# A change to a kernel

A Trainium2 kernel in Tile. Each change is traced through the code before it is run; then its result is given, and at the end why.

## The reference

~~~python
import numpy as np
def setup_inputs():
    B, S, N, D = (16, 4096, 2048, 512)
    return {'x': np.random.randn(B, S, D).astype(np.float32), 'indices': np.sort(np.stack([np.random.choice(S, N, replace=False) for _ in range(B)]), axis=1).astype(np.int64), 'w': np.random.randn(D, D).astype(np.float32)}
def reference(x, indices, w):
    B, S, D = x.shape
    N = indices.shape[1]
    b_idx = np.arange(B)[:, None]
    gathered = x[b_idx, indices, :].copy()
    cs = np.cumsum(gathered, axis=1)
    return np.matmul(cs, w).astype(np.float32)
import numpy as _np_drawn
_drawn = setup_inputs
def setup_inputs():
    _np_drawn.random.seed(137565180)
    return _drawn()
~~~

## The kernel

This version passes the check below.

~~~python
from contextlib import ExitStack
import concourse.bass as bass
import concourse.tile as tile
from concourse import bass_utils, mybir
from concourse._compat import with_exitstack
P = 128
FP32 = mybir.dt.float32
FP16 = mybir.dt.float16
U32 = mybir.dt.uint32
class Lane:
    def __init__(self, eng):
        self.eng = eng
        self.seen = {}
    def need(self, sem, value):
        if value > 0 and self.seen.get(sem.num, 0) < value:
            self.eng.wait_ge(sem, value)
            self.seen[sem.num] = value
@with_exitstack
def kernel_body(
    ctx: ExitStack,
    tc: tile.TileContext,
    x: bass.AP,
    indices: bass.AP,
    w: bass.AP,
    out: bass.AP,
):
    nc = tc.nc
    B, S, D = x.shape
    N = indices.shape[1]
    R = 2
    Q = P // R
    DC = D // P
    NT = N // P
    T = B * NT
    G = T // R
    GB = NT // R
    KI = T // P
    FIRST = 2 * R
    NG = 16
    NH = 4
    NA = 4
    NB = 2
    NC = 4
    NO = 8
    LOOP = 4
    AH = 2
    assert D == 512 and N % (R * P) == 0 and T % P == 0
    x_flat = x.rearrange("b s d -> (b s) d")
    const = ctx.enter_context(tc.tile_pool(name="const", bufs=1))
    ps = ctx.enter_context(tc.tile_pool(name="ps", bufs=1, space=bass.MemoryType.PSUM))
    idx_first = const.tile([P, FIRST, 2], U32)
    idx64 = const.tile([P, KI, 2 * P], U32)
    idxf = const.tile([P, KI, P], FP32)
    idxg = const.tile([P, KI, P], U32)
    w32 = const.tile([P, DC, D], FP32)
    w16 = const.tile([P, DC, D], FP16)
    ut = const.tile([P, R, Q], FP16)
    ident = const.tile([P, P], FP32)
    zeros = const.tile([P, D], FP16)
    spare = const.tile([P, 1], FP16)
    g32 = [const.tile([P, R, D], FP32, name=f"g32_{i}") for i in range(NG // R)]
    g16 = [const.tile([P, R, D], FP16, name=f"g16_{i}") for i in range(NH)]
    cst = [const.tile([P, DC, R, P], FP16, name=f"cst{i}") for i in range(NC)]
    ob = [const.tile([P, R, D], FP32, name=f"ob{i}") for i in range(NO)]
    pa = [ps.tile([P, DC, R, Q], FP32, name=f"pa{i}") for i in range(NA)]
    pb = [ps.tile([P, R, D], FP32, name=f"pb{i}") for i in range(NB)]
    ctx.enter_context(tc.tile_critical(no_gpsimd_drain=True))
    def sem(name):
        return tc.alloc_semaphore(name)
    s_z, s_ut, s_wc, s_if, s_pt, s_prep, s_c0, s_c1 = (
        sem(f"s_{n}") for n in ("z", "ut", "wc", "if", "pt", "prep", "c0", "c1")
    )
    s_first = [sem(f"s_first{k}") for k in range(2)]
    s_w = [sem(f"s_w{c}") for c in range(DC)]
    s_idx = [sem(f"s_idx{k}") for k in range(KI)]
    s_el = [sem(f"s_el{j}") for j in range(R)]
    s_ol = [sem(f"s_ol{j}") for j in range(R)]
    s_g = [sem(f"s_g{i}") for i in range(NG)]
    s_o = [sem(f"s_o{i}") for i in range(NO)]
    s_c = sem("s_c")
    s_a = sem("s_a")
    s_d = sem("s_d")
    s_b = sem("s_b")
    s_e = sem("s_e")
    pool, pe, dve, act, sp = (
        Lane(e) for e in (nc.gpsimd, nc.tensor, nc.vector, nc.scalar, nc.sync)
    )
    def gather(t):
        g, r = divmod(t, R)
        if g >= NG // R:
            pool.need(s_c0, R)
            pool.need(s_c, g - NG // R)
        if t < FIRST:
            pool.need(s_first[g], 16)
            ap = idx_first[:, t, 0:1]
        else:
            pool.need(s_prep, t // P + 1)
            ap = idxg[:, t // P, t % P : t % P + 1]
        nc.gpsimd.indirect_dma_start(
            out=g32[g % (NG // R)][:, r, :],
            out_offset=None,
            in_=x_flat,
            in_offset=bass.IndirectOffsetOnAxis(ap=ap, axis=0),
            element_offset=(t // NT) * S * D,
        ).then_inc(s_g[t % NG], 16)
    def cast(g):
        for t in range(R * g, R * g + R):
            act.need(s_g[t % NG], 16 * (t // NG + 1))
        act.need(s_a, R * (g - NH + 1))
        nc.scalar.copy(out=g16[g % NH][:], in_=g32[g % (NG // R)][:]).then_inc(s_c, 1)
    def cast_tile(t, done):
        g, r = divmod(t, R)
        act.need(s_g[t % NG], 16 * (t // NG + 1))
        act.need(s_a, R * (g - NH + 1))
        nc.scalar.copy(out=g16[g % NH][:, r], in_=g32[g % (NG // R)][:, r]).then_inc(done, 1)
    def sums(t, first=0):
        g, r = divmod(t, R)
        if isinstance(first, int):
            if g in (0, G - 1):
                pe.need(s_c1 if g else s_c0, r + 1)
            else:
                pe.need(s_c, g)
            pe.need(s_ut, 4)
            pe.need(s_d, t - NA + 1)
        elif r == 0:
            nc.tensor.wait_ge(s_c, first + g)
        for c in range(DC):
            mm = nc.tensor.matmul(
                out=pa[t % NA][:, c],
                lhsT=g16[g % NH][:, r, c * P : (c + 1) * P],
                rhs=ut[:],
                start=(c == 0),
                stop=(c == DC - 1),
            )
        mm.then_inc(s_a, 1)
    def carry(t):
        g, r = divmod(t, R)
        dve.need(s_b, R * (g - NC + 1))
        dve.need(s_a, t + 1)
        dst = cst[g % NC][:, :, :, r * Q : (r + 1) * Q]
        if t % NT == 0:
            nc.vector.tensor_copy(out=dst, in_=pa[t % NA][:]).then_inc(s_d, 1)
            return
        e = (r - 1) % R
        last = cst[(t - 1) // R % NC][:, :, R - 1, e * Q + Q - 1 : e * Q + Q]
        dve.need(s_d, t)
        nc.vector.tensor_tensor(
            out=dst,
            in0=pa[t % NA][:],
            in1=last.unsqueeze(2).broadcast_to([P, DC, R, Q]),
            op=mybir.AluOpType.add,
        ).then_inc(s_d, 1)
    def project(g, j, first=0):
        if isinstance(first, int):
            pe.need(s_wc, DC)
            pe.need(s_d, R * (g + 1))
            pe.need(s_e, g - NB + 1)
        elif j == 0:
            nc.tensor.wait_ge(s_d, R * first + R * (g + 1))
            nc.tensor.wait_ge(s_e, first + (g - NB + 1))
        for c in range(DC):
            mm = nc.tensor.matmul(
                out=pb[g % NB][:, j],
                lhsT=cst[g % NC][:, c, j, :],
                rhs=w16[:, c, :],
                start=(c == 0),
                stop=(c == DC - 1),
            )
        mm.then_inc(s_b, 1)
    def drain(g):
        act.need(s_o[g % NO], 16 * (g // NO))
        act.need(s_b, R * (g + 1))
        nc.scalar.copy(out=ob[g % NO][:], in_=pb[g % NB][:]).then_inc(s_e, 1)
    def store(g):
        b, h = divmod(g, GB)
        dst = out[b, h * R * P : (h + 1) * R * P, :].rearrange("(p j) d -> p j d", j=R)
        sp.need(s_e, g + 1)
        nc.sync.dma_start(out=dst, in_=ob[g % NO][:]).then_inc(s_o[g % NO], 16)
    def drain_last(j, lane, copy):
        g = G - 1
        lane.need(s_o[g % NO], 16 * (g // NO))
        lane.need(s_b, R * g + j + 1)
        copy(out=ob[g % NO][:, j], in_=pb[g % NB][:, j]).then_inc(s_el[j], 1)
    def store_last():
        b, h = divmod(G - 1, GB)
        dst = out[b, h * R * P : (h + 1) * R * P, :].rearrange("(p j) d -> p j d", j=R)
        for j in range(R):
            sp.need(s_el[j], 1)
            nc.sync.dma_start(out=dst[:, j], in_=ob[(G - 1) % NO][:, j]).then_inc(s_ol[j], 16)
    with nc.allow_non_contiguous_dma(reason="a few indices, one per partition"):
        for k, eng in enumerate((nc.sync, nc.scalar)):
            t = k * R
            eng.dma_start(
                out=idx_first[:, t : t + R, :],
                in_=indices[0, t * P : (t + R) * P]
                .bitcast(U32)
                .rearrange("(t p w) -> p t w", p=P, w=2),
            ).then_inc(s_first[k], 16)
    idx_rows = indices.bitcast(U32).rearrange("b (t q) -> (b t) q", q=2 * P)
    for k in range(KI):
        nc.sync.dma_start(
            out=idx64[:, k, :], in_=idx_rows[k * P : (k + 1) * P, :]
        ).then_inc(s_idx[k], 16)
    for c in range(DC):
        nc.sync.dma_start(out=w32[:, c, :], in_=w[c * P : (c + 1) * P, :]).then_inc(s_w[c], 16)
    for g in range(G - 1):
        store(g)
    store_last()
    for g in range(G - NO, G - 1):
        sp.need(s_o[g % NO], 16 * (g // NO + 1))
    for j in range(R):
        sp.need(s_ol[j], 16)
    nc.gpsimd.memset(ident[:], 1.0).then_inc(s_ut, 1)
    nc.gpsimd.memset(ut[:], 1.0).then_inc(s_ut, 1)
    pool.need(s_ut, 2)
    nc.gpsimd.affine_select(
        out=ident[:],
        in_=ident[:],
        compare_op=mybir.AluOpType.is_equal,
        fill=0.0,
        base=0,
        pattern=[[-1, P]],
        channel_multiplier=1,
    ).then_inc(s_ut, 1)
    nc.gpsimd.affine_select(
        out=ut[:],
        in_=ut[:],
        compare_op=mybir.AluOpType.is_ge,
        fill=0.0,
        base=0,
        pattern=[[1, R], [R, Q]],
        channel_multiplier=-1,
    ).then_inc(s_ut, 1)
    for t in range(T):
        gather(t)
    nc.gpsimd.drain()
    def busy(n):
        pe.need(s_z, 1)
        for _ in range(n):
            nc.tensor.matmul(
                out=pb[NB - 1][:, R - 1], lhsT=zeros[:, :P], rhs=zeros[:], start=True, stop=True
            )
    nc.vector.memset(zeros[:], 0.0).then_inc(s_z, 1)
    for k in range(KI):
        dve.need(s_idx[k], 16)
        nc.vector.tensor_copy(out=idxf[:, k, :], in_=idx64[:, k, 0::2]).then_inc(s_if, 1)
    busy(9)
    for k in range(KI):
        pe.need(s_ut, 3)
        pe.need(s_if, k + 1)
        nc.tensor.transpose(
            out=pb[k % NB][:, 0, :P], in_=idxf[:, k, :], identity=ident[:]
        ).then_inc(s_pt, 1)
    busy(10)
    for k in range(KI):
        dve.need(s_pt, k + 1)
        nc.vector.tensor_copy(out=idxg[:, k, :], in_=pb[k % NB][:, 0, :P]).then_inc(s_prep, 1)
    for c in range(DC // 2, DC):
        dve.need(s_w[c], 16)
        nc.vector.tensor_copy(out=w16[:, c, :], in_=w32[:, c, :]).then_inc(s_wc, 1)
    for t in range(T):
        carry(t)
    drain_last(0, dve, nc.vector.tensor_copy)
    def step(g, first=0):
        for j in range(R):
            project(g, j, first)
            if not isinstance(first, int) or g + AH < G:
                sums(R * (g + AH) + j, first)
    for t in range(R):
        sums(t)
    pe.need(s_prep, KI)
    for j in range(R):
        project(0, j)
        sums(R + j)
    for t in range(2 * R, R * (AH + 1)):
        sums(t)
    for g in range(1, LOOP):
        step(g)
    with nc.tensor.Fori(LOOP, G - LOOP, LOOP) as first:
        for g in range(LOOP):
            step(g, first)
    for g in range(G - LOOP, G - AH - 1):
        step(g)
    project(G - 3, 0)
    project(G - 3, 1)
    sums(T - 2)
    project(G - 2, 0)
    sums(T - 1)
    project(G - 2, 1)
    project(G - 1, 0)
    project(G - 1, 1)
    act.need(s_z, 1)
    nc.scalar.copy(out=spare[:], in_=zeros[:, :1])
    for c in range(DC // 2):
        act.need(s_w[c], 16)
        nc.scalar.copy(out=w16[:, c, :], in_=w32[:, c, :]).then_inc(s_wc, 1)
    for t in range(R):
        cast_tile(t, s_c0)
    for g in range(1, AH + 1):
        cast(g)
    for g in range(G - 1):
        if g + AH + 1 < G - 1:
            cast(g + AH + 1)
        elif g + AH + 1 == G - 1:
            for t in range(T - R, T):
                cast_tile(t, s_c1)
        drain(g)
    drain_last(1, act, nc.scalar.copy)
_INS = ['x', 'indices', 'w']
_OUTS = [((16, 2048, 512), 'float32')]
def kernel(**inputs):
    import numpy as _np
    import concourse.bacc as _bacc
    import concourse.tile as _tile
    from concourse import mybir as _mybir
    from concourse.bass_utils import run_bass_kernel_spmd as _run
    nc = _bacc.Bacc("TRN2", target_bir_lowering=False, num_devices=1)
    arrays, args = {}, []
    for name in _INS:
        a = _np.ascontiguousarray(inputs[name])
        if a.dtype.kind in "iu":
            a = a.astype(_np.int64)
        arrays[f"in_{name}_dram"] = a
        args.append(nc.dram_tensor(f"in_{name}_dram", a.shape, _mybir.dt.from_np(a.dtype), kind="ExternalInput").ap())
    for i, (shape, dtype) in enumerate(_OUTS):
        dt = _mybir.dt.from_np(_np.dtype(dtype))
        args.append(nc.dram_tensor(f"out_{i}_dram", shape, dt, kind="ExternalOutput").ap())
    with _tile.TileContext(nc) as tc:
        kernel_body(tc, *args)
    r = _run(nc, [arrays], core_ids=[0])
    got = tuple(r.results[0][f"out_{i}_dram"] for i in range(len(_OUTS)))
    return got[0]
~~~

## The check

Each version is built for the chip and then run in the instruction-level simulator with its race detector on. The run must end, and the outputs must be finite and agree with the reference within bounds. A version can fail by a data race, a semaphore race, a deadlock, NaN or inf, wrong values, a read of memory that it has not written, or a refusal by the build. The simulator fills memory that was never written with NaN and refuses most reads of bytes that still belong to an earlier tile. Tile gives a tile its slot at its first write; tiles of one tag take their slots in the order in which the code first writes them, while other ready work may be reordered; a deadlock over slots is found when the kernel is built.

## Change 1, to the kernel above

~~~diff
--- before.py
+++ after.py
@@ -42,7 +42,6 @@
     NB = 2
     NC = 4
     NO = 8
-    LOOP = 4
     AH = 2
     assert D == 512 and N % (R * P) == 0 and T % P == 0
     x_flat = x.rearrange("b s d -> (b s) d")
@@ -106,24 +105,18 @@
     def cast(g):
         for t in range(R * g, R * g + R):
             act.need(s_g[t % NG], 16 * (t // NG + 1))
-        act.need(s_a, R * (g - NH + 1))
         nc.scalar.copy(out=g16[g % NH][:], in_=g32[g % (NG // R)][:]).then_inc(s_c, 1)
     def cast_tile(t, done):
         g, r = divmod(t, R)
         act.need(s_g[t % NG], 16 * (t // NG + 1))
-        act.need(s_a, R * (g - NH + 1))
         nc.scalar.copy(out=g16[g % NH][:, r], in_=g32[g % (NG // R)][:, r]).then_inc(done, 1)
-    def sums(t, first=0):
+    def sums(t):
         g, r = divmod(t, R)
-        if isinstance(first, int):
-            if g in (0, G - 1):
-                pe.need(s_c1 if g else s_c0, r + 1)
-            else:
-                pe.need(s_c, g)
-            pe.need(s_ut, 4)
-            pe.need(s_d, t - NA + 1)
-        elif r == 0:
-            nc.tensor.wait_ge(s_c, first + g)
+        if g in (0, G - 1):
+            pe.need(s_c1 if g else s_c0, r + 1)
+        else:
+            pe.need(s_c, g)
+        pe.need(s_d, t - NA + 1)
         for c in range(DC):
             mm = nc.tensor.matmul(
                 out=pa[t % NA][:, c],
@@ -135,7 +128,6 @@
         mm.then_inc(s_a, 1)
     def carry(t):
         g, r = divmod(t, R)
-        dve.need(s_b, R * (g - NC + 1))
         dve.need(s_a, t + 1)
         dst = cst[g % NC][:, :, :, r * Q : (r + 1) * Q]
         if t % NT == 0:
@@ -150,14 +142,8 @@
             in1=last.unsqueeze(2).broadcast_to([P, DC, R, Q]),
             op=mybir.AluOpType.add,
         ).then_inc(s_d, 1)
-    def project(g, j, first=0):
-        if isinstance(first, int):
-            pe.need(s_wc, DC)
-            pe.need(s_d, R * (g + 1))
-            pe.need(s_e, g - NB + 1)
-        elif j == 0:
-            nc.tensor.wait_ge(s_d, R * first + R * (g + 1))
-            nc.tensor.wait_ge(s_e, first + (g - NB + 1))
+    def project(g, j):
+        pe.need(s_d, min(R * (g + 1) + j, T))
         for c in range(DC):
             mm = nc.tensor.matmul(
                 out=pb[g % NB][:, j],
@@ -166,10 +152,10 @@
                 start=(c == 0),
                 stop=(c == DC - 1),
             )
-        mm.then_inc(s_b, 1)
+        if j == R - 1 or g == G - 1:
+            mm.then_inc(s_b, 1)
     def drain(g):
-        act.need(s_o[g % NO], 16 * (g // NO))
-        act.need(s_b, R * (g + 1))
+        act.need(s_b, g + 1)
         nc.scalar.copy(out=ob[g % NO][:], in_=pb[g % NB][:]).then_inc(s_e, 1)
     def store(g):
         b, h = divmod(g, GB)
@@ -179,7 +165,7 @@
     def drain_last(j, lane, copy):
         g = G - 1
         lane.need(s_o[g % NO], 16 * (g // NO))
-        lane.need(s_b, R * g + j + 1)
+        lane.need(s_b, g + j + 1)
         copy(out=ob[g % NO][:, j], in_=pb[g % NB][:, j]).then_inc(s_el[j], 1)
     def store_last():
         b, h = divmod(G - 1, GB)
@@ -251,7 +237,7 @@
         nc.tensor.transpose(
             out=pb[k % NB][:, 0, :P], in_=idxf[:, k, :], identity=ident[:]
         ).then_inc(s_pt, 1)
-    busy(10)
+    busy(5)
     for k in range(KI):
         dve.need(s_pt, k + 1)
         nc.vector.tensor_copy(out=idxg[:, k, :], in_=pb[k % NB][:, 0, :P]).then_inc(s_prep, 1)
@@ -261,32 +247,29 @@
     for t in range(T):
         carry(t)
     drain_last(0, dve, nc.vector.tensor_copy)
-    def step(g, first=0):
-        for j in range(R):
-            project(g, j, first)
-            if not isinstance(first, int) or g + AH < G:
-                sums(R * (g + AH) + j, first)
+    pe.need(s_ut, 4)
     for t in range(R):
         sums(t)
     pe.need(s_prep, KI)
+    pe.need(s_wc, DC)
     for j in range(R):
         project(0, j)
         sums(R + j)
     for t in range(2 * R, R * (AH + 1)):
         sums(t)
-    for g in range(1, LOOP):
-        step(g)
-    with nc.tensor.Fori(LOOP, G - LOOP, LOOP) as first:
-        for g in range(LOOP):
-            step(g, first)
-    for g in range(G - LOOP, G - AH - 1):
-        step(g)
+    for g in range(1, G - AH - 1):
+        for j in range(R):
+            sums(R * (g + AH) + j)
+            project(g, j)
+    pe.need(s_e, G - NB - 2)
     project(G - 3, 0)
     project(G - 3, 1)
     sums(T - 2)
+    pe.need(s_e, G - NB - 1)
     project(G - 2, 0)
     sums(T - 1)
     project(G - 2, 1)
+    pe.need(s_e, G - NB)
     project(G - 1, 0)
     project(G - 1, 1)
     act.need(s_z, 1)
@@ -299,6 +282,7 @@
     for g in range(1, AH + 1):
         cast(g)
     for g in range(G - 1):
+        act.need(s_o[g % NO], 16 * (g // NO))
         if g + AH + 1 < G - 1:
             cast(g + AH + 1)
         elif g + AH + 1 == G - 1:
~~~

### Trace

1. The hunks in order.
 - `LOOP` goes.
 - `cast` and `cast_tile` lose their `s_a` waits (buffers `g16`).
 - `sums` loses its register form and its `s_ut` wait.
 - `carry` loses its `s_b` wait (buffers `cst`).
 - `project` loses its `s_wc` and `s_e` waits (banks `pb`), and its `s_d` target becomes `min(R * (g + 1) + j, T)`.
 - `s_b` is raised once per group, and twice for the last group; `drain` and `drain_last` take new targets.
 - `busy(10)` becomes `busy(5)`.
 - The PE program is unrolled, with `sums` before `project` in each step. `s_ut`, `s_wc` and three `s_e` waits are placed by hand.
 - The `s_o` wait moves ahead of the cast in the ACT loop.

2. Constants: R=2, NT=16, T=256, G=128, KI=2, NH=4, NA=4, NB=2, NC=4, NO=8, AH=2. Each `pa` is 4·2·64·4 = 2048 bytes, one bank. Each `pb` is 4096 bytes, two banks. In total 4 + 4 = 8 banks, as before.

3. Can a cast overwrite `g16` while matmuls still read it? cast(h) needs the sums of group h-4 finished. Casts 0 to 3 reuse nothing. In the ACT loop, trip g runs cast(g+3) and then drain(g).
 - At g=1, cast(4) writes `g16[0]` after drain(0) waited for `s_b` ≥ 1. That increment is on project(0,1), which follows sums(0) and sums(1) on PE.
 - At g=60, cast(63) writes `g16[3]` after drain(59) waited for `s_b` ≥ 60, on project(59,1). By then sums of groups up to 61 were issued earlier, and group 59 is the one needed.
 - At g=124, cast_tile(254) and cast_tile(255) write `g16[3]`, last used by group 123. drain(123) waited for `s_b` ≥ 124, from project(123,1), which follows sums of group 125.

 The Trainium skill's PSUM page states that matmuls start and complete in program order, so the later increment covers the earlier reads. Closed by `act.need(s_b, g + 1)`.

4. Can `carry` overwrite `cst` under a projection? carry in group h needs project(h-4) finished. It waits `dve.need(s_a, t + 1)`.
 - carry(8) writes `cst[0]` and waits for sums(8), issued in step g=2 after project(1,1), hence after project(0,1).
 - Generally sums(2h) sits in step h-2, after project(h-3,1).
 - carry(254) waits for sums(254), issued after project(125,1); project(123) is needed.

 The chain through `s_a` closes it. The carried column still has `dve.need(s_d, t)` for its same-engine read.

5. Are the `pa` banks protected? sums(t) keeps `pe.need(s_d, t - NA + 1)`. sums(4) waits for 1, so carry(0) has read `pa[0]`; sums(255) needs 252, already met. The wait is now explicit on every trip. `start=(c == 0)` still clears one whole bank at the first matmul only, so the other column ranges overwrite into clear bits.

6. Can `project` write a `pb` bank that ACT is still draining? This is a bank collision if it happens, since the `s_e` wait is gone from the steady loop. project(g) needs drain(g-2). Step g first runs sums(2(g+2)), which waits `pe.need(s_c, g)` with group g+2, so `s_c` ≥ g+2.
 - g=1: `pb[1]` was used by busy, by a transpose and by DVE's index copy. The first two are on PE; `pe.need(s_prep, KI)` covers the copy.
 - g=2: sums(8) waits for `s_c` ≥ 4, raised by cast(4) in ACT trip 1, which follows drain(0). project(2) needs drain(0).
 - g=60: sums(124) waits for 62; cast(62) is in ACT trip 59 after drain(58), the one needed.
 - g=124: sums(252) waits for 126; cast(126) is in ACT trip 123 after drain(122), the one needed.

 Does cast completion imply drain completion? The skill says the ScalarE queue is strict FIFO, and the engine executes one stream with the increment attached to the instruction. A later ACT instruction's completion therefore follows the earlier one's. The swap of `sums` ahead of `project` makes this chain tight: with the old order, project(g,0) would have had only group g+1's wait. The swap is present, so no gap is found.

7. The tail, where `project(125)` comes ahead of `sums(254)`, so no such chain stands before it. Before project(125): `s_e` ≥ 128-2-2 = 124, so drains 0 to 123; drain(123) is needed. Before project(126): ≥ 125, drain(124). Before project(127): ≥ 126, drain(125). All three match exactly.

8. Does the new `s_d` target lock PE against DVE? project(g,1) waits for 2g+3, so carry(2g+2), which needs sums(2g+2).
 - g=0: the target is 3; the order is project(0,0), sums(2), project(0,1), so sums(2) is already issued.
 - g=1: the target is 5, sums(4) is issued in the block before the loop.
 - g=124: 251, sums(250) issued in step 123.
 - g=125: 253, sums(252) issued in step 124.
 - g=126: 255, sums(254) issued.
 - g=127: min(257,256) = 256, sums(255) issued.

 carry waits only on `s_a` and `s_d`, so nothing loops back. For data, j=0 already waits for 2g+2, both halves of the group.

9. Can PE and ACT lock? sums(2(g+2)) needs cast(g+2), behind drain(g-2), which needs `s_b` ≥ g-1 from project(g-2,1), issued before. At the end, sums(254) needs cast_tile(254), behind drain(123), which needs project(123). `s_e` ≥ 125 needs drain(124), which needs project(124), issued. The early `s_o` wait in trip g asks for store(g-8), which needs `s_e` ≥ g-7, from a drain in an earlier trip. Gathers for a cast need casts eight groups back. No cycle.

10. Counts of `s_b`: groups 0 to 126 give 127, then project(127,0) makes 128 and project(127,1) 129. `drain_last` waits for g+j+1 = 128 and 129. For drain(g), the increment on j=1 also covers j=0. The DVE copy of `pb[1][:, 0]` meets PE writing `pb[1][:, 1]`, a different bank.

11. Remaining places. `pe.need(s_ut, 4)` precedes sums(0), and on PE only `sums` reads `ut`. `pe.need(s_wc, DC)` precedes project(0,0), the first reader of `w16`. `busy(5)` only shortens filler. `s_o` keeps one ordered writer: drain(g) still follows its wait in the same trip, so `ob` is safe and store(g) cannot overlap store(g-8) on that semaphore. `s_g` reuse still passes through `s_c0` and `s_c`. The unrolled Fori trips name the same tiles as before; no operand changes engine or memory.

12. Every removed wait has a surviving chain. The riskiest access is project(g,0) writing `pb[g % NB]` without its own `s_e` wait. It is closed by `pe.need(s_c, g)` in the preceding `sums`, together with ACT order putting drain(g-2) ahead of cast(g+2). The remaining doubt is whether the race detector credits that same-engine completion order across different semaphores. The forecast is a pass.

Verdict before the run: it passes the check (chance of passing: 88 in 100).

### Result

The version passed the check. It also gave the right result on a Trainium2 chip.

## Why change 1 passed

A near version failed with a data race:

~~~text
PsumBankConflict: PSUM bank conflict (core 0): PE WRITE(pb1_100) and the earlier Activation READ(pb1_100) both use PSUM bank 6, partitions 0-31, and nothing orders them: the earlier instruction is Activation instruction #256 and engine PE is only synchronized with Activation instructions through #255.
Prior Instruction I-5252 : ACT TensorCopy wait:S[s_b]>=124 out=[dt.float32@ob3_90_set:[[1024, 128], [1, 1024]]] in=[dt.float32@pb1_100_set:[[1024, 128], [1, 1024]]]  update:S[s_e]++1
[cut]
~~~

From that version to this one:

~~~diff
--- before.py
+++ after.py
@@ -262,7 +262,9 @@
             sums(R * (g + AH) + j)
             project(g, j)
+    pe.need(s_e, G - NB - 2)
     project(G - 3, 0)
     project(G - 3, 1)
     sums(T - 2)
+    pe.need(s_e, G - NB - 1)
     project(G - 2, 0)
     sums(T - 1)
~~~

It could most easily break where PE reuses a `pb` buffer. `project` no longer waits on `s_e`. In the steady loop `sums` goes first and its `pe.need(s_c, g)` supplies the order: for group 124, cast(126) follows drain(122) on ACT.

That cover stops at the tail. project(125,0) writes `pb[1]`, last read by drain(123), but the newest cast PE has waited for is cast(126), which ACT issues just before drain(123). The line that keeps it right is `pe.need(s_e, G - NB - 2)`, value 124, which covers drains 0 to 123.

The near version lacks that line. Its message names an ACT read of `pb1_100` with `s_b` ≥ 124 into `ob3_90`: that is drain(123), since 123 % 8 = 3. PE was synchronized only through Activation #255, which fits cast(126), and the read is #256. Bank 6 fits j=0 of `pb[1]`, so the writer is likely project(125,0).

The same diff adds `pe.need(s_e, G - NB - 1)`, value 125, for drain(124) before project(126,0). By the code this gap is the same; no run shows it alone.

The deciding rule is the PSUM page's: two engines on one bank and quadrant must be ordered. The message reports a breach of it.

The trace in hindsight. The forecast was right. Step 7 decided it: `s_e` ≥ 124, 125 and 126 match drains 123, 124 and 125 exactly, and the near version shows the first of these missing. Step 6 rightly limits the `s_c` chain to group 124 and earlier.

Step 5 is wrong that the `s_d` wait in `sums` is explicit on every trip: `Lane.need` drops a wait already seen, and here `pe.need(s_d, t - NA + 1)` never emits one. The `s_d` waits of `project` protect the `pa` banks: project(0,1) waits for 3 before sums(4) asks for 1, and project(g-1,1) waits for 2g+1 before sums(2g+4) asks for it. The step's conclusion holds. The `s_b` totals (127, 128, 129), the `s_d` targets (251, 253, 255, 256) and the cast trips recount correctly.

Step 12's doubt is settled for the detector: this version passes with the `s_c` chain as PE's only cover for the drains in the steady loop, and the near message counts Activation instructions in order. The chip run gave the right result too.

To carry over. When per-use semaphore waits are replaced by a chain through another engine's in-order stream, recount at the loop's tail which instruction the last chained wait reaches, and check that each remaining PSUM buffer reuse has its own wait or is covered by an earlier one.
